# A change to a kernel

A Trainium2 kernel in raw Bass. Each change is traced through the code before it is run; then its result is given, and at the end why.

## The inputs

From the reference program:

~~~python
D_MODEL = 1024
BATCH = 1
SEQ = 512
DEPTH = 2
HEAD_DIM = 64
ROT_DIM = HEAD_DIM // 4
ROPE_THETA = 500000.0
A_GROUPS = ((128, 1), (512, 4), (2048, 16))
A_HEADS = 8
B_HEADS = D_MODEL // (2 * HEAD_DIM)
D_FF = ((8 * D_MODEL // 3 + 255) // 256) * 256
CONV_WIDTH = 3
Q_BLOCK = 128
N_A_LAYERS = DEPTH // 2
N_B_LAYERS = DEPTH - N_A_LAYERS
NORM_EPS = 1e-6
SUBLN_EPS = 1e-5
NEG_INF = -1e30
kernel_name = "yoco_dilated_diffattn_convffn_block"
~~~

The reference program's inputs, by name, type and shape:

~~~text
x: float32 [1, 512, 1024]
c: float32 [1, 1024]
positions: int32 [1, 512]
mod_mix_w: float32 [2, 1024, 3072]
mod_mix_b: float32 [2, 3072]
mod_ffn_w: float32 [2, 1024, 3072]
mod_ffn_b: float32 [2, 3072]
norm_pre_mix: float32 [2, 1024]
norm_post_mix: float32 [2, 1024]
norm_pre_ffn: float32 [2, 1024]
norm_post_ffn: float32 [2, 1024]
ffn_w_gate: float32 [2, 1024, 2816]
ffn_w_up: float32 [2, 1024, 2816]
ffn_conv_w: float32 [2, 3, 2816]
ffn_conv_b: float32 [2, 2816]
ffn_w_down: float32 [2, 2816, 1024]
a_w_qkv: float32 [1, 1024, 4608]
a_w_o: float32 [1, 512, 1024]
kv_norm: float32 [1024]
kv_mod_w: float32 [1024, 2048]
kv_mod_b: float32 [2048]
b_w_k: float32 [1024, 1024]
b_w_v: float32 [1024, 1024]
b_w_q: float32 [1, 1024, 1024]
b_lambda_q1: float32 [1, 64]
b_lambda_k1: float32 [1, 64]
b_lambda_q2: float32 [1, 64]
b_lambda_k2: float32 [1, 64]
b_subln: float32 [1, 128]
b_w_o: float32 [1, 1024, 1024]
~~~

## The kernel

This version passes the check below. Parts that the changes do not touch are left out, as marked.

~~~python
import math
from contextlib import ExitStack
import numpy as np
import concourse.bass as bass
from concourse import mybir
F32 = mybir.dt.float32
F32R = mybir.dt.float32r
BF16 = mybir.dt.bfloat16
I32 = mybir.dt.int32
ALU = mybir.AluOpType
ACT = mybir.ActivationFunctionType
AX = mybir.AxisListType
P = 128
# ... lines 14 to 22 left out
CLASSES = 4
# ... lines 24 to 27 left out
        self.stream, self.k, self.step, self.before = stream, k, step, before
# ... lines 29 to 39 left out
    def done(self, sig, ahead=0):
        return self._number(sig, ahead, 1)
    def here(self, sig, ahead=0):
        event = self.n.get(sig.stream, 0) + ahead
        return sig.sems[event % sig.k], sig.step
# ... lines 45 to 47 left out
    def passed(self, stream, events=1):
        self.n[stream] = self.n.get(stream, 0) + events
# ... lines 50 to 71 left out
def yoco_trunk(nc, x, c, positions, mod_mix_w, mod_mix_b, mod_ffn_w, mod_ffn_b,
# ... lines 73 to 76 left out
    _, T, D = x.shape
    FF = ffn_w_gate.shape[2]
    DT = D // P
    FT = FF // P
    NT = T // P
    A_INNER = a_w_o.shape[1]
    PAIRS = A_INNER // P
    HEADS_B = b_w_q.shape[2] // P
    PAIRS_0 = 20
# ... lines 86 to 92 stand in the diff
    C_ROW, PRE_MIX, POST_MIX, PRE_FFN, POST_FFN, KVN = 0, DT, 3 * DT, 5 * DT, 7 * DT, 9 * DT
    NVEC = 10 * DT
    CONV = 4 * FT
    with ExitStack() as ctx:
        def sb(name, shape, dt=F32, where=ctx):
            return where.enter_context(nc.sbuf_tensor(name, shape, dt))
        x_tok = sb("x_tok", [P, NT, D])
        raw = sb("raw", [P, 3, 1024])
        whi = sb("whi", [P, 3, 1024], F32R)
# ... lines 102 to 107 stand in the diff
        onesf = sb("onesf", [P, P])
        identb = sb("identb", [P, P], BF16)
        band = sb("band", [P, 7 * P], BF16)
        near = sb("near", [P, 2 * P], BF16)
        causal = sb("causal", [P, T], BF16)
        cosT = sb("cosT", [P, T])
        sinT = sb("sinT", [P, T])
# ... lines 115 to 125 left out
        tmp = sb("tmp", [P, 4, T])
        gb = sb("gb", [P, D])
# ... lines 128 to 137 left out
        ffn_mem, l0_mem, l1_mem = ExitStack(), ExitStack(), ExitStack()
        with ffn_mem:
            hhi = sb("hhi", [P, DT, T], F32R, ffn_mem)
            hlo = sb("hlo", [P, DT, T], F32R, ffn_mem)
            ghi = sb("ghi", [P, FT, T], F32R, ffn_mem)
            glo = sb("glo", [P, FT, T], F32R, ffn_mem)
        with l0_mem:
            sb("h_area0", [P, 2 * DT, T], F32, l0_mem)
            qhi, qlo, khi0, klo0 = (sb(name, [P, 3, T], F32R, l0_mem) for name in ("qhi", "qlo", "khi0", "klo0"))
            vA = sb("vA", [P, 3, NT, A_INNER], F32, l0_mem)
            qkB = sb("qkB", [P, 6, T], F32, l0_mem)
            prob = sb("prob", [P, 2, 6 * P], F32, l0_mem)
            probT = sb("probT", [P, 2, 6 * P], F32, l0_mem)
# ... lines 151 to 156 stand in the diff
            last_row_lo = sb("last_row_lo", [P, D], F32R, o_mem)
        with ExitStack() as start_mem:
            xn0 = sb("xn0", [P, NT, D], F32, start_mem)
            z0 = sb("z0", [P, DT, T], F32, start_mem)
            mstart = sb("mstart", [P, DT, DT // 2, 4 * P], F32, start_mem)
            macc0 = sb("macc0", [P, DT, P], F32, start_mem)
            rows = sb("rows", [P, 4, P], F32, start_mem)
# ... lines 164 to 166 left out
            posi = sb("posi", [P, T], I32, start_mem)
            ang = sb("ang", [P, 3, T], F32, start_mem)
        with l1_mem:
            sb("h_area1", [P, 2 * DT, T], F32, l1_mem)
            khi = sb("khi", [P, DT, T], F32R, l1_mem)
            klo = sb("klo", [P, DT, T], F32R, l1_mem)
            qk_even = [sb(name, [P, T], F32R, l1_mem) for name in ("qhi1", "qlo1", "khi1", "klo1")]
            qkB1 = sb("qkB1", [P, 2, T], F32, l1_mem)
            prob1 = sb("prob1", [P, 2, 2, T], F32, l1_mem)
            aprobT = sb("aprobT", [P, 2, T], F32, l1_mem)
            ohi1 = sb("ohi1", [P, HEADS_B, T], F32R, l1_mem)
            olo1 = sb("olo1", [P, HEADS_B, T], F32R, l1_mem)
        with ExitStack() as v_mem:
# ... lines 180 to 183 left out
        oraw = tmp[:, 3, :].rearrange("p (n d) -> p n d", n=NT)
        squares = macc[:, 0, :]
        def token_buffers(name, start):
# ... lines 187 to 194 stand in the diff
            macc_late = sb("macc_late", [P, 2 * PAIRS_LATE, P], F32, mem)
        def pb(name, shape):
            return ctx.enter_context(nc.psum_tensor(name, shape, F32))
        ps = pb("ps", [P, 8, T])
# ... lines 199 to 215 left out
        w_landed = signal("w_landed", "chunk", 3, 16)
        hi_ready = signal("hi_ready", "chunk")
        lo_ready = signal("lo_ready", "chunk")
        chunk_used = signal("chunk_used", "chunk")
# ... lines 220 to 241 left out
        ps_ready = signal("ps_ready", "punit")
# ... lines 243 to 249 left out
        o_turned = signal("o_turned", "ojob")
# ... lines 251 to 275 left out
        s_chain = signal("s_chain", "schain")
# ... lines 277 to 311 left out
        def unit_cols(n):
            first = P if n == 1 else 0
            return slice(first, first + (n + 1) * P)
# ... lines 315 to 322 stand in the diff
            return FFN[0] + 2 * pair if pair < 12 else MIX[0] + 2 * DT + 2 * (pair - 12)
        def tile_cols(j):
            return slice(j * P, (j + 1) * P)
        def by_class(ap):
            return ap.rearrange("p (i c) -> p c i", c=CLASSES)
        def classed(ap):
            return ap.rearrange("p (c i) -> p c i", c=CLASSES)
        def score_mask0(cls):
            return band[:, (3 - cls) * P:(3 - cls) * P + T]
        block = ctx.enter_context(nc.Block())
        @block.sync
        def _(sp):
            at = Count(sp)
            def load(src, cols=P):
                sp.wait_ge(*at.done(lo_ready, -3))
                k = src.shape[1]
                dst = raw[:, at.at("chunk", 3), 0:k * cols].rearrange("p (k n) -> p k n", n=cols)
                sp.dma_start(dst, src).then_inc(*at.here(w_landed))
                at.passed("chunk")
            def load_rows(w, kt):
                for k in range(kt):
                    sp.wait_ge(*at.done(lo_ready, -3))
                    sp.dma_start(raw[:, at.at("chunk", 3), :], w[k * P:(k + 1) * P, :]).then_inc(*at.here(w_landed))
# ... lines 346 to 348 left out
            sp.dma_start(rows[C_ROW:C_ROW + DT, 0, :], c[0].rearrange("(r n) -> r n", n=P)).then_inc(*at.here(vec_landed))
            for dst, src in ((PRE_MIX, norm_pre_mix), (POST_MIX, norm_post_mix), (PRE_FFN, norm_pre_ffn), (POST_FFN, norm_post_ffn)):
                sp.dma_start(rows[dst:dst + 2 * DT, 0, :], src.rearrange("l (r n) -> (l r) n", n=P)).then_inc(*at.here(vec_landed))
            sp.dma_start(rows[KVN:KVN + DT, 0, :], kv_norm.rearrange("(r n) -> r n", n=P)).then_inc(*at.here(vec_landed))
            sp.dma_start(x_tok[:], x[0].rearrange("(t p) d -> p t d", p=P)).then_inc(*at.here(x_landed))
            def load_values(g, n):
                sp.wait_ge(*at.done(lo_ready, -3))
                first, cols = (g * 3 + 2) * A_INNER, value_cols(g)
                src = a_w_qkv[0][2 * n * P:(2 * n + 2) * P, first:first + cols]
                sp.dma_start(raw[:, at.at("chunk", 3), 0:2 * cols].rearrange("p (k n) -> p k n", n=cols),
                             src.rearrange("(k p) n -> p k n", p=P)).then_inc(*at.here(w_landed))
                at.passed("chunk")
            def load_last_values(c):
                sp.wait_ge(*at.done(lo_ready, -3))
                for g in (1, 2):
# ... lines 364 to 368 left out
                    else:
                        sp.dma_start(dst, src).then_inc(*at.here(w_landed))
                at.passed("chunk")
                at.passed("vchunk")
            for half in range(2):
                for j in range(4 * half, 4 * half + 4):
                    col, k0 = half * 4 * P + (D if j % 4 > 1 else 0), j % 2 * (D // 2)
                    sp.dma_start(mstart[:, j], mod_mix_w[0][k0:k0 + D // 2, col:col + 4 * P].rearrange("(k p) n -> p k n", p=P)).then_inc(mods_landed[j].sems[0], 16)
# ... lines 377 to 424 left out
        def _(pe):
# ... lines 426 to 431 left out
            def project(rhs, k0, k1, ksteps=DT, first=True, last=True, stride=P, col0=0, done=True, open_=True):
                bank = acc[at.at("bank", 3)]
                slot = at.at("chunk", 3)
                if open_:
                    if first:
                        pe.wait_ge(*at.done(acc_free, -3))
                    pe.wait_ge(*at.done(lo_ready))
# ... lines 439 to 441 left out
                if done:
                    mm.then_inc(*at.here(chunk_used))
# ... lines 444 to 470 left out
            def spread_gain(diag):
                pe.wait_ge(*at.done(diag_ready))
                at.passed("diag")
                bank = job()
                job_done(pe.matmul(bank, onesf[:], diag, start=True, stop=True))
            def token_products(hi, lo, slot, t, k, first, last):
                return row_products(hi, lo, whi[:, slot, :], wlo[:, slot, :], t, k, first, last)
            def row_products(hi, lo, row_hi, row_lo, t, k, first, last):
                for n, (part, w) in enumerate(((hi, row_hi), (hi, row_lo), (lo, row_hi))):
                    for half in range(2):
                        mm = pe.matmul(ps[:, 2 * t + half, :], part[:, k, tile_cols(t)], w[:, half * 512:half * 512 + 512],
                                       start=(first and n == 0), stop=(last and n == 2))
                return mm
            def enter(sources, order):
                norms = len(set(order))
                banks, slots = [], []
# ... lines 487 to 490 left out
                def half(b, h, k0=0, k1=DT):
                    cols = slice(2 * P * h, 2 * P * h + 2 * P)
                    hi, lo = sources[b]
# ... lines 494 to 497 left out
                for h in range(2):
                    seen = -1
                    for n, b in enumerate((0, 2, 1) if norms > 1 else (0, 1, 2)):
                        if order[b] > seen:
                            seen = order[b]
                            pe.wait_ge(*at.done(n_ready, norms * h + seen))
                        if h == 0:
                            pe.wait_ge(*at.done(lo_ready, b))
# ... lines 506 to 510 left out
                        if h == 1 and not last:
                            mm.then_inc(*at.here(chunk_used, b))
                if norms > 1:
                    half(2, 1, DT - 1, DT).then_inc(*at.here(chunk_used, 2))
# ... lines 515 to 519 left out
            def turn_x(t):
                pe.wait_ge(*at.done(u_ready, t | 1))
                pe.wait_ge(*at.done(x_rms, t))
                for k in range(DT):
                    col = (k % 2) * 2 * P + (t % 2) * P
                    ins = pe.matmul(ps[:, t // 2 * 4 + k // 2, col:col + P], x_tok[:, t, tile_cols(k)], rdiag[:, t, :],
                                    start=True, stop=True)
                ins.then_inc(*at.here(x_turned, t))
            def token_stage(hi, lo, kt, diags=None, gated=False, norms=True, turn_last=None, lead=1):
                def operands(k, b=0):
                    if gated:
                        pe.wait_ge(*at.done(g_ready, k))
                    pe.wait_ge(*at.done(lo_ready, b))
                def spreads():
                    if turn_last is not None:
                        turn_last()
                    for diag in diags or ():
                        spread_gain(diag)
                    pe.wait_ge(*at.done(t_free, -2))
                    pe.wait_ge(*at.done(t_free, -1))
                for b in range(3):
                    pe.wait_ge(*at.done(acc_free, -1 - b))
                for k in range(lead):
                    operands(k, k)
# ... lines 544 to 572 stand in the diff
                    at.passed("tok", NT)
            pe.wait_ge(*at.done(consts_ready))
            pe.wait_ge(*at.done(vec_landed, VECS - 1))
            def turn_rows(n, r):
                bank = job()
                job_done(pe.transpose(bank[:, 0:n], rows[0:n, r, :], identf[0:n, 0:n]))
# ... lines 579 to 602 left out
            def values_chunk(g, c, between=None):
                pe.wait_ge(*at.done(lo_ready))
# ... lines 605 to 621 left out
                mm.then_inc(*at.here(chunk_used))
# ... lines 623 to 651 left out
            def part(half):
# ... lines 653 to 655 left out
                if half == 0:
                    pe.wait_ge(*at.done(pair_free, -2))
                    pe.wait_ge(*at.done(lo_ready))
                for k in range(half * DT // 2, (half + 1) * DT // 2):
                    mm = product(bank, (slot, slice(k * P, (k + 1) * P)), h[0](k), h[1](k), k == 0, k == DT - 1)
                if half:
                    mm.then_inc(*at.here(chunk_used))
# ... lines 663 to 670 left out
            def attend_pair(proj, pair):
# ... lines 672 to 680 left out
                def scores_pair(p):
                    if p:
                        pe.wait_ge(*at.done(maxed, 2 * p - 1))
                    for wide, close in ((0, 1), (1, 0)):
# ... lines 685 to 690 left out
                        mm.then_inc(*at.here(ps_ready if wide else close_done, p))
# ... lines 692 to 713 left out
                def last_values(p):
                    if p:
                        pe.wait_ge(*at.done(v_out, p - 1 - NT))
                    else:
                        pe.wait_ge(*at.done(lo_ready))
                        pe.wait_ge(*at.done(lo_ready, 1))
                    for k in range(DT):
# ... lines 721 to 724 left out
                        if p == NT - 1 and k % 4 == 3:
                            mm.then_inc(*at.here(chunk_used, k // 4))
# ... lines 727 to 731 left out
                def lead_of_a(t, k):
                    pe.wait_ge(*at.done(lo_ready, k))
# ... lines 734 to 811 left out
            for pair in range(PAIRS):
                attend_pair(pair < PAIRS - 1, pair)
            def output_of_a():
                slots = [(at.n["chunk"] + k) % 3 for k in range(PAIRS)]
                def products(t, k):
                    if k == PAIRS - 1:
                        return row_products(ohi, olo, last_row_hi, last_row_lo, t, k, False, True)
                    return token_products(ohi, olo, slots[k], t, k, k == 0, False)
                pe.wait_ge(*at.done(o_out, -1))
                turn_tiles([oA[:, PAIRS - 1, t, :] for t in range(NT)])
                early, late = (3, 2) if at.at("tjob", 2) else (2, 3)
# ... lines 823 to 826 left out
                pe.wait_ge(*at.done(lo_ready, 3))
# ... lines 828 to 830 left out
                for k in range(2 if early == 2 else 0, 4):
                    mm = products(2, k)
                    if early == 3 and k == 1:
                        mm.then_inc(chunk_used.sems[0], 2)
# ... lines 835 to 847 stand in the diff
            def ffn(pairs, norms):
                h = tiles(hhi, hlo)
                enter((h, h, h), (0, 0, 0))
                for n in range(2 * FT):
# ... lines 852 to 854 left out
                    if n % 2 == 0:
# ... lines 856 to 858 left out
                        if ft in SPREADS:
                            spread_gain(tmp[:, 3, :])
                if pairs == PAIRS_0:
                    at.passed("mod", 2 * PAIRS_LATE)
                token_stage(ghi, glo, FT, gated=True, norms=norms)
                at.passed("ff", FT)
            ffn(PAIRS_0, True)
            def values_b(g, c, ts):
                slot = at.at("chunk", 3) if g or c == 3 else (at.n["chunk"] + c) % 3
                for t in ts:
                    if g and c == 0:
                        pe.wait_ge(*at.done(v_out, t - NT))
                    for k in (2 * c, 2 * c + 1):
                        w = slice(k % 2 * T, k % 2 * T + T)
                        for n, (a, b) in enumerate(((khi, whi), (khi, wlo), (klo, whi))):
# ... lines 874 to 878 left out
            def part_of_b(kind, half):
                hi, lo = (khi, klo) if kind else (hhi, hlo)
                bank = ps[:, at.at("abank", 2), :]
                slot = at.at("chunk", 3)
                if half == 0:
                    pe.wait_ge(*at.done(pair_free, -2))
                    pe.wait_ge(*at.done(lo_ready))
                for k in range(half * DT // 2, (half + 1) * DT // 2):
                    mm = product(bank, (slot, slice(k * P, (k + 1) * P)), hi[:, k, :], lo[:, k, :], k == 0, k == DT - 1)
                if half:
                    mm.then_inc(*at.here(chunk_used))
                    at.passed("chunk")
                    at.passed("abank")
            def enter_b():
                pe.wait_ge(*at.done(n_ready, 0))
                for c in range(3):
                    pe.wait_ge(*at.done(lo_ready, c))
# ... lines 896 to 900 left out
                for c in range(3):
                    values_b(0, c, (2, 3)).then_inc(*at.here(chunk_used, c))
                at.passed("chunk", 3)
                pe.wait_ge(*at.done(lo_ready))
                values_b(0, 3, range(NT)).then_inc(*at.here(chunk_used))
# ... lines 906 to 916 left out
                for c in range(DT // 2):
                    pe.wait_ge(*at.done(lo_ready))
                    values_b(1, c, range(NT)).then_inc(*at.here(chunk_used))
# ... lines 920 to 969 left out
            def lead_of_b(t, half, ks):
                slots = [(at.n["chunk"] + k) % 3 for k in range(3)]
                for k in ks:
                    pe.wait_ge(*at.done(lo_ready, k))
                    hi, lo = row_of_b(k, slots)
# ... lines 975 to 1015 left out
            def output_of_b():
                slots = [(at.n["chunk"] + k) % 3 for k in range(3)]
                def products(t, k):
                    return row_products(ohi1, olo1, *row_of_b(k, slots), t, k, k == 0, k == HEADS_B - 1)
# ... lines 1020 to 1029 left out
                products(3, 1)
                pe.wait_ge(*at.done(b_read, -1))
                pe.wait_ge(*at.done(lo_ready, 7))
                for t in (0, 1):
# ... lines 1034 to 1050 stand in the diff
            output_of_b()
            ffn(4, False)
        @block.scalar
        def _(act):
            at = Count(act)
            def split_last_row_of_a():
                slot = (at.n.get("chunk", 0) + 2) % 3
                act.wait_ge(*at.done(w_landed, 2))
                act.activation(last_row_hi[:], raw[:, slot, :], ACT.Copy).then_inc(*at.here(hi_ready, 2))
            def split_head(ahead=2, values_too=False):
                slot = (at.n.get("chunk", 0) + ahead) % 3
                act.wait_ge(*at.done(w_landed, ahead))
                if values_too:
                    act.wait_ge(*at.done(v_landed))
                    at.passed("vchunk")
                act.wait_ge(*at.done(chunk_used, ahead - 3))
                act.activation(whi[:, slot, :], raw[:, slot, :], ACT.Copy).then_inc(*at.here(hi_ready, ahead))
# ... lines 1068 to 1072 left out
                at.passed("tjob")
            def spread_gain(half):
                bank = job_ready()
# ... lines 1076 to 1089 stand in the diff
                        at.passed("chunk")
                        split_head()
                        split[0] += 1
                def square_y(t):
                    act.wait_ge(*(at.done(chunk_used, 2 - split[0]) if t == NT - 1 else at.done(y_done, t)))
                    if t:
                        act.wait_ge(*at.done(y_summed, t - 1))
                    act.activation(junk(0), token_bank(t).rearrange("p a n -> p (a n)"), ACT.Square, scale=D ** -0.5,
                                   accum_out=Y_SUM[:, t:t + 1]).then_inc(*at.here(y_summed, t))
                def square_x(t):
                    act.wait_ge(*at.done(x_new, t))
                    if t:
                        act.wait_ge(*at.done(x_summed, t - 1))
                    act.activation(junk(1), x_tok[:, t, :], ACT.Square, scale=D ** -0.5,
                                   accum_out=X_SUM[:, t:t + 1]).then_inc(*at.here(x_summed, t))
                def fronts(pair, norm, ahead=0):
                    pre, shift = norm[1:]
                    act.wait_ge(*at.done(x_turned, 2 * pair + 1))
                    act.wait_ge(*at.done(n_ready, ahead - 2))
                    slot = (at.n.get("norm", 0) + ahead) % 2
# ... lines 1110 to 1113 left out
                def heads(pair, norm):
                    hi, slot = norm[0], at.n.get("norm", 0) % 2
                    for half, made in enumerate((full_front, full_back)):
                        act.wait_ge(*at.done(made))
                        ks = slice(half * DT // 2, (half + 1) * DT // 2)
                        act.activation(hi[:, ks, pair * 2 * P:(pair + 1) * 2 * P], full[:, slot, ks, :], ACT.Copy).then_inc(*at.here(n_hi))
                        at.passed("nhi")
                    at.passed("norm")
                if not norms:
                    for t in range(NT):
                        square_y(t)
                else:
# ... lines 1126 to 1143 stand in the diff
                    for norm in norms:
                        heads(1, norm)
                    at.passed("tokx", NT)
                at.passed("tok", NT)
# ... lines 1148 to 1151 left out
            act.dma_start(posi[:], positions.to_broadcast([P, T])).then_inc(*at.here(row_landed))
            act.dma_start(rows[0:6 * DT, 1, :], mod_mix_b.rearrange("l (r n) -> (l r) n", n=P)).then_inc(*at.here(table_landed))
            act.dma_start(rows[6 * DT:12 * DT, 1, :], mod_ffn_b.rearrange("l (r n) -> (l r) n", n=P)).then_inc(*at.here(table_landed))
            act.dma_start(rows[12 * DT:14 * DT, 1, :], kv_mod_b.rearrange("(r n) -> r n", n=P)).then_inc(*at.here(table_landed))
            for layer in range(2):
                act.dma_start(rows[0:3 * FT, 2 + layer, :], ffn_conv_w[layer].rearrange("w (r n) -> (w r) n", n=P)).then_inc(*at.here(table_landed))
                act.dma_start(rows[3 * FT:4 * FT, 2 + layer, :], ffn_conv_b[layer].rearrange("(r n) -> r n", n=P)).then_inc(*at.here(table_landed))
# ... lines 1159 to 1164 left out
            for t in range(NT):
                act.activation(junk(0), x_tok[:, t, :], ACT.Square, scale=D ** -0.5,
# ... lines 1167 to 1170 left out
            for t in range(2):
                act.activation(xn0[:, t, :], x_tok[:, t, :], ACT.Copy, scale=X_RMS[:, t:t + 1]).then_inc(*at.here(x_scaled))
                at.passed("x_scaled")
            for k in range(DT):
# ... lines 1175 to 1177 left out
                act.activation(classed(z0[:, k, :]), by_class(ps[:, 4 + k % 4, :]), ACT.Copy).then_inc(*at.here(z_out, k))
            at.passed("tjob", 7)
            def h_head(k, whole):
# ... lines 1181 to 1185 left out
                act.activation(hhi[:, k, :], z0[:, k, :], ACT.Identity, scale=gain, bias=shift).then_inc(*at.here(h_hi, k))
            def values_chunk(g, c):
                if c == DT // 2 - 1:
                    for t in range(NT):
                        act.wait_ge(*at.done(v_ready if t < NT - 1 else chunk_used))
                        act.activation(vA[:, g, t, 0:value_cols(g)], ps[:, t, 0:value_cols(g)], ACT.Copy).then_inc(*at.here(v_out))
# ... lines 1192 to 1233 left out
            def chunk(values_too=False):
                act.wait_ge(*at.done(chunk_used))
# ... lines 1236 to 1241 left out
            def attend_pair(proj, pair):
# ... lines 1243 to 1257 left out
                last = pair == PAIRS - 2
                if pair == 0:
                    at.passed("tjob")
                if proj:
# ... lines 1262 to 1264 left out
                    for p in range(CLASSES):
# ... lines 1266 to 1272 left out
                        if p < CLASSES - 1:
# ... lines 1274 to 1282 left out
                                head_of_qk(s)
                    at.passed("tjob")
                    head_of_qk(5)
# ... lines 1286 to 1291 stand in the diff
                        at.passed("ojob")
                    def last_values(p):
                        act.wait_ge(*(at.done(v_ready) if p < NT - 1 else at.done(chunk_used, 1)))
                        act.activation(vA[:, 1:3, p, (PAIRS - 1) * P:PAIRS * P], ps[:, 0, 0:2 * P].rearrange("p (g n) -> p g n", g=2),
                                       ACT.Copy).then_inc(*at.here(v_out))
# ... lines 1297 to 1311 left out
                    last_values(2)
                    read_prob(1)
                    exp(2, 1)
# ... lines 1315 to 1323 stand in the diff
                    head_of_o(1, 0)
                    read_prob(1)
                    exp(3, 1)
                    normalised(2, 0)
                    head_of_o(2, 4)
# ... lines 1329 to 1332 left out
                    spread_gain(0)
                    spread_gain(1)
# ... lines 1335 to 1337 left out
                at.passed("unit", 2 * CLASSES)
                if not proj:
                    read_head_of_o(classed_o(ohi, PAIRS - 1), True)
            def classed_o(a, pair):
                return a[:, pair, :].rearrange("p (i c) -> p c i", c=CLASSES)
# ... lines 1343 to 1348 left out
            for pair in range(PAIRS):
                attend_pair(pair < PAIRS - 1, pair)
            token_stage(PAIRS, buffers_a, [(hhi, 1, FFN[0])], split_ahead=1)
            def ffn(layer, pairs):
                def feature_tile(ft):
                    base = layer * CONV
                    act.wait_ge(*at.done(chunk_used))
                    act.activation(tmp[:, 0, :], acc[at.at("bank", 3)], ACT.Identity,
                                   bias=convc[:, base + 3 * FT + ft:base + 3 * FT + ft + 1],
                                   scale=convc[:, base + 2 * FT + ft:base + 2 * FT + ft + 1]).then_inc(*at.here(tap_ready))
# ... lines 1359 to 1363 left out
                    act.activation(ghi[:, ft, :], tmp[:, 2, :], ACT.Copy).then_inc(*at.here(g_hi))
# ... lines 1365 to 1373 left out
                for ft in range(FT):
                    feature_tile(ft)
                    if layer == 0 and ft in (12, 13):
                        table = (cosT, sinT)[ft - 12]
                        act.activation(by_class(tmp[:, 3, :]), classed(table[:]), ACT.Copy).then_inc(*at.here(table_natural))
                        act.wait_ge(*at.done(table_natural))
                        act.activation(table[:], tmp[:, 3, :], ACT.Copy).then_inc(*at.here(table_natural, 1))
# ... lines 1381 to 1385 left out
            def values_of_b(g, c):
                if c == DT // 2 - 1:
                    for t in range(NT):
                        act.wait_ge(*at.done(v_ready if t < NT - 1 else chunk_used))
                        act.activation(vB[:, 4 * g:4 * g + 4, t, :], ps[:, V_BANKS[t], :].rearrange("p (h n) -> p h n", h=4),
                                       ACT.Copy).then_inc(*at.here(v_out))
# ... lines 1392 to 1395 left out
            def head_of(kind, head):
# ... lines 1397 to 1399 left out
                act.activation(dst[:], qkB1[:, kind, :], ACT.Copy, **(dict() if kind else dict(scale=SCORE_SCALE))).then_inc(*at.here(qk_hi))
# ... lines 1401 to 1408 left out
            def read_turned_b(head, group):
# ... lines 1410 to 1413 left out
                act.activation(aprobT[:, (head + group) % 2, cols], ps[:, 5, cols], ACT.Copy).then_inc(*at.here(b_read))
                at.passed("bjob")
            def out_b(head, group):
                act.wait_ge(*at.done(b_pv, 3 * head + group))
                for j, n in enumerate(GROUPS[group]):
                    act.activation(oraw[:, n, :], ps[:, 6, tile_cols(j)], ACT.Copy, scale=rden[:, n, 0:1]).then_inc(*at.here(b_out, 4 * head + n))
# ... lines 1420 to 1423 left out
            def norm_b(head, n):
                act.wait_ge(*at.done(o_rms, 4 * head + n))
                act.activation(osb1[:, n, :], oraw[:, n, :], ACT.Copy, scale=osum[:, 2, n:n + 1]).then_inc(*at.here(o_normed, 4 * head + n))
            def head_of_out(head):
                act.wait_ge(*at.done(b_turned))
                act.activation(ohi1[:, head, :], ps[:, 5, :], ACT.Copy, scale=small[:, SUBG:SUBG + 1]).then_inc(*at.here(s_chain))
                at.passed("schain")
                at.passed("bjob")
            def split_row(k):
                at.passed("chunk")
                slot = (at.n["chunk"] + 2) % 3
                act.wait_ge(*at.done(w_landed, 2))
                act.activation(row_of_b(k, ())[0], raw[:, slot, :], ACT.Copy).then_inc(*at.here(hi_ready, 2))
# ... lines 1437 to 1481 left out
                norm_b(head, 2)
            out_b(HEADS_B - 1, 2)
            norm_b(HEADS_B - 1, 3)
# ... lines 1485 to 1491 stand in the diff
        def _(dve):
            at = Count(dve)
            def chain(ins):
# ... lines 1495 to 1497 left out
            def split_rest(ahead=2):
                slot = (at.n.get("chunk", 0) + ahead) % 3
                dve.wait_ge(*at.done(hi_ready, ahead))
                head = whi[:, slot, :].bitcast(F32)
                dve.tensor_tensor(wlo[:, slot, :], raw[:, slot, :], head, ALU.subtract).then_inc(*at.here(lo_ready, ahead))
# ... lines 1503 to 1514 left out
                at.passed("diag")
            def split_last_row_of_a():
                slot = (at.n.get("chunk", 0) + 2) % 3
# ... lines 1518 to 1528 stand in the diff
                def split_next():
                    if norms:
                        at.passed("chunk")
                        split_rest()
                        split[0] += 1
                def gained(t):
                    dve.wait_ge(*at.done(y_summed, t))
                    if t >= 2:
                        dve.wait_ge(*at.done(x_new, t - 2))
                    dve.tensor_tensor(u[:, t % 2, :], token_bank(t).rearrange("p a n -> p (a n)"), gb[:], ALU.mult).then_inc(*at.here(u_ready, t))
                def added(t):
                    dve.wait_ge(*at.done(u_ready, t))
                    dve.wait_ge(*at.done(y_rms, t))
                    dve.scalar_tensor_tensor(x_tok[:, t, :], u[:, t % 2, :], Y_RMS[:, t:t + 1], x_tok[:, t, :],
                                             ALU.mult, ALU.add).then_inc(*at.here(x_new, t))
                def backs(pair, norm, ahead=0):
                    pre, shift = norm[2:]
                    dve.wait_ge(*at.done(x_turned, 2 * pair + 1))
                    dve.wait_ge(*at.done(n_ready, ahead - 2))
                    slot = (at.n.get("norm", 0) + ahead) % 2
# ... lines 1549 to 1553 left out
                def rests(pair, norm):
                    hi, lo = norm[:2]
                    slot = at.n.get("norm", 0) % 2
                    for half in range(2):
                        dve.wait_ge(*at.done(n_hi))
                        at.passed("nhi")
                        if half:
                            dve.wait_ge(*at.done(full_back))
                        ks, cols = slice(half * DT // 2, (half + 1) * DT // 2), slice(pair * 2 * P, (pair + 1) * 2 * P)
                        ins = dve.tensor_tensor(lo[:, ks, cols], full[:, slot, ks, :], hi[:, ks, cols].bitcast(F32), ALU.subtract)
                    ins.then_inc(*at.here(n_ready))
                    at.passed("norm")
                dve.wait_ge(*at.done(t_free, -2))
                dve.wait_ge(*at.done(t_free, -1))
                if not norms:
                    for t in range(NT):
                        gained(t)
                        added(t)
                else:
                    gained(0)
# ... lines 1574 to 1589 stand in the diff
                    for norm in norms:
                        rests(1, norm)
                    at.passed("tokx", NT)
# ... lines 1593 to 1711 left out
            def h_rest(k, whole):
# ... lines 1713 to 1718 left out
                dve.tensor_tensor(hlo[:, k, :], tmp[:, k % 3, :], hhi[:, k, :].bitcast(F32), ALU.subtract).then_inc(*at.here(h_ready, k))
# ... lines 1720 to 1743 left out
            def rope(dst, bank, free, ahead=0):
                part, whole = tmp[:, 0, :], tmp[:, 1, :]
                dve.wait_ge(*at.done(chunk_used, ahead))
                dve.wait_ge(*at.done(roped, -1))
                dve.tensor_tensor(whole, bank, cosT[:], ALU.mult)
                dve.stream_shuffle(part, bank, partner).then_inc(*at.here(free))
                dve.wait_ge(*at.done(free))
                chain(dve.tensor_tensor(part, part, sinT[:], ALU.mult))
                dve.tensor_tensor(dst, part, whole, ALU.add).then_inc(*at.here(roped))
# ... lines 1753 to 1792 left out
            def attend_pair(proj, pair):
                def maxima(p):
                    dve.wait_ge(*at.done(ps_ready, p))
# ... lines 1796 to 1802 left out
                def rest_of_o(n, bank):
                    dve.wait_ge(*at.done(s_chain))
                    at.passed("schain")
                    hi, lo = (a[:, n, :].rearrange("p (i c) -> p c i", c=CLASSES) for a in (ohi, olo))
                    return dve.tensor_tensor(lo, classed(bank), hi.bitcast(F32), ALU.subtract)
                if proj:
# ... lines 1809 to 1839 left out
                    at.passed("tjob", 4 * CLASSES)
                    pair_columns((6, 8, 12)[pair], (2, 4, 2)[pair])
                else:
# ... lines 1843 to 1847 left out
                    maxima(2)
                    def last_rest_of_o(n, bank):
                        rest_of_o(n, ps[:, bank, :]).then_inc(*at.here(o_split))
                        at.passed("ojob")
# ... lines 1852 to 1862 stand in the diff
                    last_rest_of_o(2, 4)
                    gain_diagonal(0, 0, tmp[:, 2, :])
                    gain_diagonal(0, 1, tmp[:, 3, :])
                    at.passed("chunk")
# ... lines 1867 to 1869 left out
                at.passed("unit", 2 * CLASSES)
                at.passed("punit", CLASSES)
                if not proj:
                    job_read(rest_of_o(PAIRS - 1, job_ready()))
# ... lines 1874 to 1876 left out
            for pair in range(PAIRS):
                if pair == PAIRS - 1:
                    pre_scale(1, FFN[0], PRE_FFN)
                    post_gain(1, FFN[0], POST_FFN)
                attend_pair(pair < PAIRS - 1, pair)
            token_stage(PAIRS, buffers_a, [(hhi, hlo, 1, FFN[0])], split_ahead=1)
            def mod_start(pair):
                return MIX[1] + 2 * pair if pair < 12 else KV + 2 * (pair - 12)
            def ffn(layer, pairs, start, gain):
                def tap(t, ft):
                    col = layer * CONV + t * FT + ft
                    return convc[:, col:col + 1]
                def feature_tile(ft):
# ... lines 1890 to 1906 left out
                    dve.wait_ge(*at.done(chunk_used))
# ... lines 1908 to 1916 left out
                    dve.tensor_tensor(glo[:, ft, :], tmp[:, 2, :], ghi[:, ft, :].bitcast(F32), ALU.subtract).then_inc(*at.here(g_ready))
# ... lines 1918 to 1970 left out
            def rest_of_out(head):
                dve.wait_ge(*at.done(s_chain))
                at.passed("schain")
                dve.scalar_tensor_tensor(olo1[:, head, :], ps[:, 5, :], small[:, SUBG:SUBG + 1], ohi1[:, head, :].bitcast(F32),
                                         ALU.mult, ALU.subtract).then_inc(*at.here(b_read))
            def split_row(k):
                at.passed("chunk")
                slot = (at.n["chunk"] + 2) % 3
                dve.wait_ge(*at.done(hi_ready, 2))
                hi, lo = row_of_b(k, ())
                dve.tensor_tensor(lo, raw[:, slot, :], hi.bitcast(F32), ALU.subtract).then_inc(*at.here(lo_ready, 2))
# ... lines 1982 to 2021 left out
                    split_row(4 if head == HEADS_B - 2 else 6)
            split_row(7)
            rest_of_out(HEADS_B - 1)
# ... lines 2025 to 2031 stand in the diff
        def _(pool):
            at = Count(pool)
            def chain(ins):
# ... lines 2035 to 2045 left out
            reach = WINDOW // CLASSES
# ... lines 2047 to 2049 left out
            for b0, n, low, high in ((0, 3, 0, reach - 1), (3, 1, 0, reach), (4, 3, 1, reach)):
                part = band[:, b0 * P:(b0 + n) * P].rearrange("p (b k) -> p b k", k=P)
                chain(select(part, [[0, n], [-1, P]], -low, 1, MASKED))
                chain(select(part, [[0, n], [1, P]], high, -1, MASKED))
# ... lines 2054 to 2060 left out
            def token_stage(norms):
                def of_y(t):
                    pool.wait_ge(*at.done(y_summed, t))
                    rms(Y_RMS, Y_SUM, slice(t, t + 1)).then_inc(*at.here(y_rms, t))
                def of_x(t):
                    pool.wait_ge(*at.done(x_summed, t))
                    chain(rms(X_RMS, X_SUM, slice(t, t + 1)))
                    pool.tensor_scalar(rdiag[:, t, :], identf[:], X_RMS[:, t:t + 1], None, ALU.mult).then_inc(*at.here(x_rms, t))
                for t in range(NT):
                    of_y(t)
                    if norms:
                        of_x(t)
                at.passed("tok", NT)
                if norms:
                    at.passed("tokx", NT)
# ... lines 2076 to 2137 left out
~~~

## The check

Each version is built for the chip and then run in the instruction-level simulator with its race detector on. The run must end, and the outputs must be finite and agree with the reference within bounds. A version can fail by a data race, a semaphore race, a deadlock, NaN or inf, wrong values, a read of memory that it has not written, or a refusal by the build. The simulator fills memory that was never written with NaN and refuses most reads of bytes that still belong to an earlier tile.

## Change 1, to the kernel above

~~~diff
--- before.py
+++ after.py
@@ -86,7 +86,7 @@
     PAIRS_LATE = 8
     LAG = 2
     SPREADS = (8, 10)
-    WARM, WARM_START, WARM_SUMS = 24, 8, 12
+    WARM, WARM_START, WARM_SUMS = 8, 8, 12
     assert (T, D, NT) == (512, 1024, CLASSES) and FT == 22 and PAIRS == 4 and HEADS_B == 8
     MIX, FFN, KV = (0, 3 * DT), (6 * DT, 9 * DT), 12 * DT
     NMOD = 14 * DT
@@ -102,6 +102,8 @@
         wlo = sb("wlo", [P, 3, 1024], F32R)
         with ExitStack() as odd_mem:
             qk_odd = [sb(name, [P, T], F32R, odd_mem) for name in ("qhi2", "qlo2", "khi2", "klo2")]
+        with ExitStack() as odd_mem:
+            row7 = [sb(name, [P, D], F32R, odd_mem) for name in ("row7_hi", "row7_lo")]
         mraw = sb("mraw", [P, 2, DT // 2, 2 * P])
         macc = sb("macc", [P, DT, P])
         identf = sb("identf", [P, P])
@@ -151,6 +153,7 @@
             oA = sb("oA", [P, PAIRS, NT, P], F32, l0_mem)
             masks = sb("masks", [P, (6 * CLASSES + 2) * P], BF16, l0_mem)
         with ExitStack() as o_mem:
+            sb("o_before", [P, 2 * DT, T], F32, o_mem)
             ohi = sb("ohi", [P, PAIRS, T], F32R, o_mem)
             olo = sb("olo", [P, PAIRS, T], F32R, o_mem)
             last_row_hi = sb("last_row_hi", [P, D], F32R, o_mem)
@@ -187,8 +190,8 @@
             with ExitStack() as mem:
                 sb(name + "_before", [P, start], F32, mem)
                 return [sb(name + "_u", [P, 2, D], F32, mem), sb(name + "_h", [P, 2, DT, 2 * P], F32, mem)]
-        buffers_a = token_buffers("a", 8 * 1024)
-        buffers_ffn = token_buffers("f", 43 * 512)
+        buffers_a = token_buffers("a", 14 * 1024)
+        buffers_ffn = token_buffers("f", 42 * 512)
         buffers_b = token_buffers("b", 16 * 1024)
         with ExitStack() as mem:
             sb("late_before", [P, 39 * 512], F32, mem)
@@ -315,8 +318,10 @@
         def row_of_b(k, slots):
             if k < 3:
                 return whi[:, slots[k], :], wlo[:, slots[k], :]
-            a, j = ((khi, klo), 2 * (k - 3)) if k < 7 else ((hhi, hlo), 0)
-            return tuple(part[:, j:j + 2, :].rearrange("p a n -> p (a n)") for part in a)
+            if k == 7:
+                return row7[0][:], row7[1][:]
+            return tuple(part[:, 2 * (k - 3):2 * (k - 3) + 2, :].rearrange("p a n -> p (a n)") for part in (khi, klo))
+        SPARE = [glo[:, j:j + 2, :].rearrange("p a n -> p (a n)") for j in (0, 2)]
         def value_cols(g):
             return (PAIRS if g == 0 else PAIRS - 1) * P
         def mod_column(pair):
@@ -544,29 +549,29 @@
                     for t in (0, 1):
                         token_products(hi, lo, (at.n["chunk"] + k) % 3, t, k, k == 0, False)
                 spreads()
-                for k in range(kt - 3):
+                rows = 4 if norms else 3
+                for k in range(kt - rows):
                     if k >= lead:
                         operands(k)
                     for t in range(2 if k < lead else 0, NT):
                         mm = token_products(hi, lo, at.at("chunk", 3), t, k, k == 0, False)
                     mm.then_inc(*at.here(chunk_used))
                     at.passed("chunk")
-                slots = [(at.n["chunk"] + b) % 3 for b in range(3)]
+                last_rows = [(whi[:, (at.n["chunk"] + b) % 3, :], wlo[:, (at.n["chunk"] + b) % 3, :]) for b in range(3)] + [SPARE]
                 for t in range(NT):
-                    for b in range(3):
+                    for b in range(rows):
                         if t == 0:
-                            operands(kt - 3 + b, b)
-                        mm = token_products(hi, lo, slots[b], t, kt - 3 + b, kt == 3 and b == 0, b == 2)
+                            operands(kt - rows + b, b)
+                        if norms and t == NT - 1 and b < 2:
+                            turn_x(b)
+                        mm = row_products(hi, lo, *last_rows[b], t, kt - rows + b, False, b == rows - 1)
                         if t == NT - 1:
                             mm.then_inc(*at.here(chunk_used, b))
-                            if b == 1 and norms:
-                                turn_x(0)
                     if t < NT - 1:
                         mm.then_inc(*at.here(y_done))
                         at.passed("ydone")
-                at.passed("chunk", 3)
+                at.passed("chunk", rows)
                 if norms:
-                    turn_x(1)
                     pe.wait_ge(*at.done(u_ready, 2))
                     keep_warm(WARM, ps[:, 4, :])
                 else:
@@ -835,13 +840,14 @@
                 mm.then_inc(*at.here(y_done))
                 at.passed("ydone")
                 for k in range(2 if early == 3 else 0, 3):
+                    if k == 2:
+                        turn_x(0)
                     mm = products(3, k)
                     if k:
                         mm.then_inc(chunk_used.sems[0], 3 - k)
-                turn_x(0)
+                turn_x(1)
                 products(3, 3).then_inc(*at.here(chunk_used, 3))
                 at.passed("chunk", PAIRS)
-                turn_x(1)
                 pe.wait_ge(*at.done(u_ready, 2))
                 keep_warm(WARM, ps[:, 4, :])
             output_of_a()
@@ -1034,17 +1040,16 @@
                     products(t, 7).then_inc(*at.here(y_done))
                     at.passed("ydone")
                 for k in range(HEADS_B):
+                    if k in (4, 6):
+                        turn_x(k // 2 - 2)
                     mm = products(2, k)
                     if k < 2:
                         mm.then_inc(*at.here(chunk_used, k))
                 mm.then_inc(*at.here(y_done))
                 at.passed("ydone")
                 for k in range(2, HEADS_B):
-                    if k == HEADS_B - 1:
-                        turn_x(0)
                     products(3, k).then_inc(*at.here(chunk_used, k))
                 at.passed("chunk", HEADS_B)
-                turn_x(1)
                 pe.wait_ge(*at.done(u_ready, 2))
                 keep_warm(WARM, ps[:, 4, :])
                 at.passed("unit1", 4 * HEADS_B)
@@ -1076,14 +1081,15 @@
                 job_read(act.activation(gb[:, half * T:half * T + T], bank, ACT.Copy))
             def junk(j):
                 return tmp[:, 2 * j:2 * j + 2, :].rearrange("p a n -> p (a n)")
-            def token_stage(kt, buffers, norms, diags=False, split_ahead=0):
+            def token_stage(kt, buffers, norms, split_ahead=0, last_apart=False):
                 full = buffers[1]
-                if diags:
-                    spread_gain(0)
-                    spread_gain(1)
                 for k in range(split_ahead, kt - 3):
                     at.passed("chunk")
-                    split_head()
+                    if k == kt - 4 and norms:
+                        act.wait_ge(*at.done(w_landed, 2))
+                        act.activation(SPARE[0], raw[:, (at.n["chunk"] + 2) % 3, :], ACT.Copy).then_inc(*at.here(hi_ready, 2))
+                    else:
+                        split_head()
                 split = [0]
                 def split_next():
                     if norms:
@@ -1126,18 +1132,23 @@
                     square_y(0)
                     square_x(0)
                     square_y(1)
-                    square_y(2)
                     square_x(1)
-                    split_next()
-                    square_y(3)
-                    square_x(2)
+                    if not last_apart:
+                        square_y(2)
                     for n, norm in enumerate(norms):
                         fronts(0, norm, n)
                     heads(0, norms[0])
-                    square_x(3)
+                    if last_apart:
+                        square_y(2)
+                        square_x(2)
+                    split_next()
+                    square_y(3)
+                    if not last_apart:
+                        square_x(2)
+                    split_next()
                     for norm in norms[1:]:
                         heads(0, norm)
-                    split_next()
+                    square_x(3)
                     split_next()
                     for n, norm in enumerate(norms):
                         fronts(1, norm, n)
@@ -1286,6 +1297,7 @@
                     normalised(3, 1)
                 else:
                     def head_of_o(n, bank):
+                        act.wait_ge(*at.done(ps_ready, 3))
                         act.wait_ge(*at.done(o_turned))
                         act.activation(classed_o(ohi, n), classed(ps[:, bank, :]), ACT.Copy).then_inc(*at.here(s_chain))
                         at.passed("schain")
@@ -1315,9 +1327,9 @@
                     last_values(3)
                     chunk()
                     normalised(1, 0)
-                    head_of_o(0, 1)
                     chunk()
                     at.passed("tjob")
+                    head_of_o(0, 1)
                     normalised(1, 1)
                     read_prob(0)
                     exp(3, 0)
@@ -1485,7 +1497,7 @@
             split_row(7)
             head_of_out(HEADS_B - 1)
             at.passed("unit1", 4 * HEADS_B)
-            token_stage(HEADS_B, buffers_b, [(hhi, 4, FFN[1])], split_ahead=HEADS_B - 3)
+            token_stage(HEADS_B, buffers_b, [(hhi, 4, FFN[1])], split_ahead=HEADS_B - 3, last_apart=True)
             ffn(1, 4)
             token_stage(FT, buffers_ffn, [])
         @block.vector
@@ -1518,11 +1530,16 @@
                 dve.wait_ge(*at.done(hi_ready, 2))
                 dve.tensor_tensor(last_row_lo[:], raw[:, slot, :], last_row_hi[:].bitcast(F32),
                                   ALU.subtract).then_inc(*at.here(lo_ready, 2))
-            def token_stage(kt, buffers, norms, late=None, split_ahead=0):
+            def token_stage(kt, buffers, norms, late=None, split_ahead=0, last_apart=False):
                 u, full = buffers
                 for k in range(split_ahead, kt - 3):
                     at.passed("chunk")
-                    split_rest()
+                    if k == kt - 4 and norms:
+                        dve.wait_ge(*at.done(hi_ready, 2))
+                        dve.tensor_tensor(SPARE[1], raw[:, (at.n["chunk"] + 2) % 3, :], SPARE[0].bitcast(F32),
+                                          ALU.subtract).then_inc(*at.here(lo_ready, 2))
+                    else:
+                        split_rest()
                     if late is not None:
                         late(k)
                 split = [0]
@@ -1574,16 +1591,22 @@
                     added(0)
                     gained(1)
                     added(1)
-                    gained(2)
-                    added(2)
-                    split_next()
-                    gained(3)
+                    if not last_apart:
+                        gained(2)
                     for n, norm in enumerate(norms):
                         backs(0, norm, n)
+                    rests(0, norms[0])
+                    if last_apart:
+                        gained(2)
+                        added(2)
+                    split_next()
+                    if not last_apart:
+                        added(2)
+                    gained(3)
                     added(3)
-                    for norm in norms:
+                    split_next()
+                    for norm in norms[1:]:
                         rests(0, norm)
-                    split_next()
                     split_next()
                     for n, norm in enumerate(norms):
                         backs(1, norm, n)
@@ -1852,11 +1875,11 @@
                     mod_halves(1)
                     inverses(2)
                     rest_of_chunk()
-                    last_rest_of_o(0, 1)
                     rest_of_chunk()
                     maxima(3)
                     at.passed("tjob", 8)
                     pair_columns(14, 2)
+                    last_rest_of_o(0, 1)
                     last_rest_of_o(1, 0)
                     dve.wait_ge(*at.done(t_free, -1))
                     post_gain(0, MIX[0], POST_MIX)
@@ -2025,7 +2048,7 @@
             at.passed("unit1", 4 * HEADS_B)
             dve.wait_ge(*at.done(t_free, -1))
             pre_scale(4, FFN[1], PRE_FFN + DT)
-            token_stage(HEADS_B, buffers_b, [(hhi, hlo, 4, FFN[1])], split_ahead=HEADS_B - 3)
+            token_stage(HEADS_B, buffers_b, [(hhi, hlo, 4, FFN[1])], split_ahead=HEADS_B - 3, last_apart=True)
             ffn(1, 4, lambda pair: FFN[1] + 2 * DT + 2 * pair, 3)
             token_stage(FT, buffers_ffn, [])
         @block.gpsimd
~~~

### Trace

1. Hunks in order.
   - WARM goes from 24 to 8.
   - `row7` is a new pair of [P, 1024] tensors in a second `odd_mem`, over the bytes of `qk_odd`.
   - `o_before` pushes `ohi`, `olo` and `last_row_*` up by 16 tiles of 512 floats.
   - `buffers_a` starts at 14*1024 and `buffers_ffn` at 42*512.
   - `row_of_b(7)` uses `row7`. `SPARE` names `glo[:, 0:2]` and `glo[:, 2:4]`.
   - PE `token_stage` ends on four rows when `norms`, the fourth from SPARE. `turn_x` moves earlier in three places.
   - ACT and DVE `token_stage` split row kt-4+3 into SPARE and reorder squares, gains and splits, with `last_apart`.
   - `head_of_o` gains a wait on `ps_ready`, and `head_of_o(0, 1)` moves after the second chunk.

2. Map of the shared region, in units of 512 floats from its base.
   - `ffn_mem`: hhi 0-8, hlo 8-16, ghi 16-38, glo 38-60.
   - `l0_mem`: area 0-16, qhi/qlo/khi0/klo0 16-28, vA 28-40.
   - `o_mem` now: ohi 16-20, olo 20-24, last_row_hi 24-26, last_row_lo 26-28.
   - `buffers_a`: u 28-32, full 32-40. It starts where last_row_lo ends, and it clears hhi/hlo.
   - `buffers_ffn`: u 42-46, full 46-54. SPARE: 38-40 and 40-42.
   - `macc_late`: `late_before` is 39*512, then 2*8*128 = 2048 floats, so 39-43.

3. Is the row number of SPARE right? With `kt = 22` and chunk base C, the ACT loop runs k = 0..18. At k = 0 it passes one chunk and splits C+3. At k = 18 it splits C+21, which is row 21. PE reaches `last_rows` at C+18, giving slots for rows 18, 19, 20 and SPARE for b = 3, row 21. The indices agree.

4. Are rows 0 to 3 of glo still read when SPARE is written? ACT waits for `w_landed` of row 21. That load waits `at.done(lo_ready, -3)`, row 18, whose head split waited `chunk_used` of row 15. TensorE matmuls complete in program order, so rows 0 to 3 are finished for every t. This reader is closed.

5. Does u overwrite live glo rows? `gained(0)` follows tile 0's sums. Rows 18 to 21 sit in 56-60 and full ends at 54. The glo readers are clear.

6. Chunk slots after the last four rows: ACT stands at C+19 after its loop. `split_next` takes C+22, slot of row 19, waiting `chunk_used` with ahead -1. PE increments that at t = 3, b = 1. `square_y(3)` waits `chunk_used` at 2 - split[0] = 1 from C+20, which is row 21. The counts meet.

7. Can the earlier `turn_x` hang? At t = 3, b = 0 PE waits `u_ready` 1 and `x_rms` 0. These need `y_summed` 0 and 1, tiles already completed, and `added(0)`. `turn_x(1)` needs `x_rms` 1, from `square_x(1)`, which ACT now issues before `square_y(2)`. The pool order y0 x0 y1 x1 y2 agrees. With `last_apart`, `square_y(2)` follows `heads(0)`, which needs `turn_x(0)` and `turn_x(1)`. In `output_of_b` both are issued before tile 2's `y_done`, with no need of tile 2. No cycle appears. They write banks 0 to 3, which `u_ready` 0 and 1 have released.

8. `macc_late` against SPARE and u: who holds 39-43 during this stage? DVE calls `late(k)` inside the row loop of `token_stage`, and PE passes `at.passed("mod", 2 * PAIRS_LATE)` just before it. The body of `late` is left out, but the tensor's name and its size 2*PAIRS_LATE fit partial sums of the late modulation. The old start of 43*512 was exactly the end of `macc_late`, which kept u off it.

9. Could its sums be consumed before SPARE is written at k = 18? Partials across partitions have to be summed by an engine with a cross-partition path, and here TensorE fits. PE's `token_stage` is printed in full. Between `spreads()` and the last row it issues only `token_products`, `row_products`, `turn_x` and `keep_warm`. The row products hold `ps[:, 0..7]`, which is 8 banks of 2 KiB, all of PSUM as the Trainium skill gives it. No bank is left for a sum. The reads therefore come after the rows, later than the SPARE writes.

10. By number: SPARE[0] covers 38-40 and so columns 0 to 3 of `macc_late`; SPARE[1] covers 40-42, columns 4 to 11; u[0] at 42-44 covers columns 12 to 15. Columns 0 to 11 are overwritten by row 21 of the down weights, and the gained token lies over the rest of the tensor. The printed code shows no copy of them elsewhere. By elimination these look like the FFN[1] shift and scale columns: 20 pairs serve MIX[1] and KV, and `ffn(1, 4, ...)` begins at `FFN[1] + 2 * DT`. Layer 1's FFN norm would use them.

11. Would the detector object first? ACT's write of SPARE[0] follows `w_landed`, which rests on DVE's `lo_ready` for row 18, issued at k = 15. The early columns were probably made before then if DVE makes them. SPARE[1] and u are written by DVE itself, after the calls before them in its order. A later PE reader comes after its own waits for SPARE and `u_ready` 2. Ordered clobbering is thus the likelier shape, though an accumulation by another engine would make it a race. The lines are left out.

12. `row7` lies over `qk_odd`, 2048 floats, and the stack then gives `mraw` the same base, also 2048 floats. Head 7 reads `qk_odd`, and ACT's `split_row(7)` comes after its `out_b` and `norm_b` on that head. The next `mraw` load for `ffn(1, 4)` must not land before PE's `products(3, 7)`. Its gate is in omitted lines, so this stays open as a second possible race.

13. `ohi` over `qhi`: `head_of_o` now waits `ps_ready` 3. In `scores_pair` the pass that raises `ps_ready` is last, so event 3 means the scores are done. Whether ACT's `punit` count is advanced is in omitted lines.

14. Weighing: the overlap of `macc_late` with SPARE and u follows from printed sizes, and the PE listing leaves no earlier reader. Finite weight data would be summed in place of the late modulation, giving finite but wrong outputs, unless the simulator refuses the read of bytes that now belong to `glo`. A race at the same bytes or at `row7` is the next possibility. The forecast is wrong values.

Verdict before the run: it gives wrong values (chance of passing: 24 in 100).

### Result

The version failed with a data race.

~~~text
RaceCondition: Single-core race (core 0)
WRITE(ohi) without proper synchronization with prior op READ(qhi) which is PE instruction #1702, but this WRITE is only synchronized with PE instructions through #1698.
Prior Instruction I-2518 :  PE Matmult out=[dt.float32@ps_set+1024:[[4096, 128], [1, 512]]] in=[dt.float32r@klo0_set:[[1536, 64], [1, 512]], dt.float32r@qhi_set+384:[[1536, 64], [1, 128]]] start_tensor_calc=False stop_tensor_calc=False tile_size=(64, 128) tile_position=(0, 0) 
Current Instruction I-8577 : ACT Activation wait:S[o_turned]>=1 out=[dt.float32r@ohi_set:[[2048, 128], [1, 4], [4, 128]]] in=[dt.float32@ps_set+512:[[4096, 128], [1, 512]], 0, 1, 0] func=ActivationFunctionType.Copy  update:S[s_chain]++1
~~~

## Trying a fix

Step 13 found this fault: `head_of_o` relies on `ps_ready` 3 and the count of `punit` on ACT was left open. ACT #I-8577 writes `ohi`, over `qhi`, ordered only through PE #1698, while #1702 still reads `qhi_set+384`, class 3. The count likely still stands at pair 0.

~~~diff
--- before.py
+++ after.py
@@ -1298,5 +1298,5 @@
                 else:
                     def head_of_o(n, bank):
-                        act.wait_ge(*at.done(ps_ready, 3))
+                        act.wait_ge(*at.done(ps_ready, PAIRS * CLASSES - 1 - at.n.get("punit", 0)))
                         act.wait_ge(*at.done(o_turned))
                         act.activation(classed_o(ohi, n), classed(ps[:, bank, :]), ACT.Copy).then_inc(*at.here(s_chain))
~~~

The wait now names the last of the sixteen score events whatever ACT has counted, so every reader of `qhi` and `khi0` precedes the write. DVE issues `maxima(3)` before its own rest of the output, so a cycle looks unlikely. The larger risk is a second fault: `macc_late` at 39 to 43 still overlaps SPARE and `u`, and `row7` overlaps `mraw`. Either may now show. Chance of passing: 30 in 100.

The patched version failed with a data race.

~~~text
RaceCondition: Single-core race (core 0)
WRITE(glo) without proper synchronization with prior op WRITE(macc_late) which is DVE instruction #929, but this WRITE is only synchronized with DVE instructions through #928.
Prior Instruction I-11907 : DVE TensorScalarPtr wait:S[v_chain]>=382 out=[dt.float32@macc_late_set+1280:[[2048, 128], [1, 256]]] in=[dt.float32@mraw_set+1792:[[2048, 128], [1, 256]], dt.float32@csil_set+7:[[8, 128], [1, 1]], dt.float32@macc_late_set+1280:[[2048, 128], [1, 256]]] op0=AluOpType.mult reverse0=False op1=AluOpType.add reverse1=False apply_transpose=False is_tensor_scalar_addr=False is_scalar_tensor_tensor=True is_tensor_tensor_scan=False negate_second_output=False  update:S[m_summed]++1
[cut]
~~~

### A second try, on top of the first

The first fault is gone; step 10's overlap, which it hid, now shows. DVE #929 adds into `macc_late_set+1280`. From `39 * 512` that is floats 21248 to 21504, the end of tile 41. `SPARE[0]` holds tiles 38 to 39 and `SPARE[1]` 40 to 41, so the WRITE(glo), cut from the message, is likely DVE's subtract into `SPARE[1]`, ordered through #928. The line that sets it off is `for j in (0, 2)`; `42 * 512` likewise lays `u` over the end of `macc_late`. A wait would order the writes yet lose the sums. A repair needs separate bytes. Tiles 38 to 55 offer 18 where 20 are wanted, but ghi rows 16 and 17, tiles 32 to 33, are finished before tile 0's sums, so half of `u` fits there.

~~~diff
--- before.py
+++ after.py
@@ -187,13 +187,21 @@
         oraw = tmp[:, 3, :].rearrange("p (n d) -> p n d", n=NT)
         squares = macc[:, 0, :]
-        def token_buffers(name, start):
+        def token_buffers(name, start, even_start=None):
+            even = None
+            if even_start is not None:
+                with ExitStack() as mem:
+                    sb(name + "_even_before", [P, even_start], F32, mem)
+                    even = sb(name + "_u0", [P, D], F32, mem)
             with ExitStack() as mem:
                 sb(name + "_before", [P, start], F32, mem)
-                return [sb(name + "_u", [P, 2, D], F32, mem), sb(name + "_h", [P, 2, DT, 2 * P], F32, mem)]
+                if even is None:
+                    even = sb(name + "_u0", [P, D], F32, mem)
+                odd = sb(name + "_u1", [P, D], F32, mem)
+                return [(even, odd), sb(name + "_h", [P, 2, DT, 2 * P], F32, mem)]
         buffers_a = token_buffers("a", 14 * 1024)
-        buffers_ffn = token_buffers("f", 42 * 512)
+        buffers_ffn = token_buffers("f", 46 * 512, 32 * 512)
         buffers_b = token_buffers("b", 16 * 1024)
         with ExitStack() as mem:
-            sb("late_before", [P, 39 * 512], F32, mem)
+            sb("late_before", [P, 38 * 512], F32, mem)
             macc_late = sb("macc_late", [P, 2 * PAIRS_LATE, P], F32, mem)
         def pb(name, shape):
@@ -322,5 +330,5 @@
                 return row7[0][:], row7[1][:]
             return tuple(part[:, 2 * (k - 3):2 * (k - 3) + 2, :].rearrange("p a n -> p (a n)") for part in (khi, klo))
-        SPARE = [glo[:, j:j + 2, :].rearrange("p a n -> p (a n)") for j in (0, 2)]
+        SPARE = [glo[:, j:j + 2, :].rearrange("p a n -> p (a n)") for j in (4, 6)]
         def value_cols(g):
             return (PAIRS if g == 0 else PAIRS - 1) * P
@@ -1553,9 +1561,9 @@
                     if t >= 2:
                         dve.wait_ge(*at.done(x_new, t - 2))
-                    dve.tensor_tensor(u[:, t % 2, :], token_bank(t).rearrange("p a n -> p (a n)"), gb[:], ALU.mult).then_inc(*at.here(u_ready, t))
+                    dve.tensor_tensor(u[t % 2][:], token_bank(t).rearrange("p a n -> p (a n)"), gb[:], ALU.mult).then_inc(*at.here(u_ready, t))
                 def added(t):
                     dve.wait_ge(*at.done(u_ready, t))
                     dve.wait_ge(*at.done(y_rms, t))
-                    dve.scalar_tensor_tensor(x_tok[:, t, :], u[:, t % 2, :], Y_RMS[:, t:t + 1], x_tok[:, t, :],
+                    dve.scalar_tensor_tensor(x_tok[:, t, :], u[t % 2][:], Y_RMS[:, t:t + 1], x_tok[:, t, :],
                                              ALU.mult, ALU.add).then_inc(*at.here(x_new, t))
                 def backs(pair, norm, ahead=0):
~~~

`macc_late` takes tiles 38 to 41, SPARE 42 to 45, the odd half of `u` 46 to 47 and `full` 48 to 55, below glo row 18 at 56. `gained(0)` follows tile 0's sums, hence the readers of ghi rows 16 and 17. Nothing grows. The risks are `macc_late` one tile lower, which now covers the first tile of `prob1` before a reader in left-out lines, and `row7` over `mraw`, whose load gate is also left out. Chance of passing: 57 in 100.

The patched version passed the check.

Both faults are cured, and `row7` over `mraw` raised nothing; the patched version was not run on a chip. The waits on scores and the SPARE move answer the messages. Had ACT's `punit` count stood at 12, the first patch would have left the wait as it was; that it removed the fault shows the count was short. With SPARE in glo rows 4 to 7, lowering `macc_late` keeps tile 42 from belonging to both. Splitting `u` was not tested alone. The printed sizes do put `u` over the end of `macc_late`, but that sums lie there and that the sums are still wanted when SPARE and `u` are written, and hence "yet lose the sums" and "20 are wanted", rests on left-out lines.

## Why change 1 failed

The rules come from the messages and the Trainium skill. Engines run independently, so a semaphore must order a write after another engine's read; matmuls complete in program order, so the last score event covers the earlier ones. The second message cuts off the later write, but only DVE writes the glo rows that #929 overlaps, so that race shows that issue order on DVE alone does not order two writes. Before the change `ohi` lay over `h_area0`, SPARE did not exist, and `u` began where `macc_late` ends. A chip could load overwritten queries; harm there is not run.

The trace in hindsight. Step 13 had the right overlay and line, then accepted "event 3 means the scores are done" and left open the count that decides of which pair event 3 is. Step 14 dropped this overlay from its list of possible races. The printed ends of the two `attend_pair` bodies differ: DVE passes `punit`, ACT's shows only `unit`.

Steps 2 and 10 had the SPARE overlap right. Step 11 took DVE's issue order as enough for `SPARE[1]`, and so held ordered clobbering likelier. The second message reports a race with a DVE add instead. The runs do not show when the sums are read, so the claim of step 9 and the wrong values forecast from it stay untested.

Step 12's possible `row7` race is not borne out: the patched version keeps `row7` unchanged and passes, though that settles only the simulator.

To carry over. When a change moves a buffer over operands still being read and adds a wait to guard it, work out the absolute event from that engine's own count of the stream, checking that the engine ever advances it. Do not take DVE's issue order for a wait where its instructions share bytes, and where the earlier contents are still wanted, give the new data bytes of its own, since a wait alone would not keep them.
